# A change to a kernel

A Trainium2 kernel in raw Bass. Each change is traced through the code before it is run; then its result is given, and at the end why.

## The inputs

From the reference program:

~~~python
D_MODEL = 2048
BATCH = 1
SEQ = 512
DEPTH = 2
DEC_BATCH = 8
DEC_SEQ = 1
PAST_LEN = 512
PAGE_SIZE = 128
POOL_WINDOWS = (2, 4, 8, 16)
POOL_W = D_MODEL // 2
POOL_GROUP_W = POOL_W // len(POOL_WINDOWS)
POOL_STATE = max(POOL_WINDOWS) - 1
M_HEADS = 4
M_W = D_MODEL // 2
M_HEAD_DIM = M_W // M_HEADS
M_CHUNK = 64
N_HEADS = 16
HEAD_DIM = D_MODEL // N_HEADS
N_KV = 4
Q_PER_KV = N_HEADS // N_KV
NSA_W = N_HEADS * HEAD_DIM
KV_W = 2 * N_KV * HEAD_DIM
CMP_BLOCK = 32
SEL_BLOCK = 64
SEL_TOPK = 16
WINDOW = 512
ATT_Q_BLOCK = 128
SEL_Q_BLOCK = 64
ROPE_THETA = 10000.0
ATT_SCALE = HEAD_DIM ** -0.5
IN0 = 2 * POOL_W + 5 * M_W + 2 * M_HEADS
IN1 = 2 * NSA_W + 3 * KV_W + 3 * N_HEADS
EPS = 1e-6
kernel_name = 'hybrid_pool_mlstm_nsa_step'
_drawn_inputs = setup_inputs
def setup_inputs(seed: int = 0) -> dict:
    key = jax.random.key(seed)
    ks = jax.random.split(key, 24)
    f32 = jnp.float32
    n_pages = PAST_LEN // PAGE_SIZE
    n_used = DEC_BATCH * n_pages
    n_pool = n_used + (n_used + 3) // 4
    page_table = jax.random.permutation(ks[0], n_pool)[:n_used].reshape(DEC_BATCH, n_pages).astype(jnp.int32)
    win_buf = min(WINDOW, PAST_LEN)
    def nrm(k, shape, scale):
        return jax.random.normal(k, shape, f32) * scale
    b_gate0 = jnp.concatenate([nrm(ks[13], (M_HEADS,), 0.1), 3.0 + nrm(ks[14], (M_HEADS,), 0.5)])
    return {
        'x_prompt': nrm(ks[1], (BATCH, SEQ, D_MODEL), 1.0),
        'x_sample': nrm(ks[2], (DEC_BATCH, DEC_SEQ, D_MODEL), 1.0),
        'state_pool': nrm(ks[3], (DEC_BATCH, POOL_STATE, POOL_W), 1.0),
        'state_mlstm_c': nrm(ks[4], (DEC_BATCH, M_HEADS, M_HEAD_DIM, M_HEAD_DIM), 0.05),
        'state_mlstm_n': nrm(ks[5], (DEC_BATCH, M_HEADS, M_HEAD_DIM), 0.5),
        'state_mlstm_m': nrm(ks[6], (DEC_BATCH, M_HEADS), 1.0),
        'cache_kv_cmp': nrm(ks[7], (n_pool, PAGE_SIZE, 2, N_KV, HEAD_DIM), 1.0),
        'cache_kv_sel': nrm(ks[8], (n_pool, PAGE_SIZE, 2, N_KV, HEAD_DIM), 1.0),
        'cache_kv_win': nrm(ks[9], (DEC_BATCH, win_buf, 2, N_KV, HEAD_DIM), 1.0),
        'page_table': page_table,
        'norm0_g': 1.0 + nrm(ks[10], (D_MODEL,), 0.1),
        'w_in0': nrm(ks[11], (D_MODEL, IN0), D_MODEL ** -0.5),
        'b_gate0': b_gate0,
        'w_pool': nrm(ks[12], (len(POOL_WINDOWS), POOL_GROUP_W, POOL_GROUP_W), POOL_GROUP_W ** -0.5),
        'pool_scale': 1.0 + nrm(ks[15], (POOL_W,), 0.1),
        'mh_norm_g': 1.0 + nrm(ks[16], (M_W,), 0.1),
        'w_out0': nrm(ks[17], (POOL_W + M_W, D_MODEL), (POOL_W + M_W) ** -0.5),
        'norm1_g': 1.0 + nrm(ks[18], (D_MODEL,), 0.1),
        'w_in1': nrm(ks[19], (D_MODEL, IN1), D_MODEL ** -0.5),
        'b_gate1': nrm(ks[20], (3 * N_HEADS,), 0.1),
        'w_out1': nrm(ks[21], (NSA_W, D_MODEL), NSA_W ** -0.5),
        'final_g': 1.0 + nrm(ks[22], (D_MODEL,), 0.1),
    }
def setup_inputs(seed=0):
    import zlib
    import numpy as np
    out = dict(_drawn_inputs(seed))
    spreads = {}
    factors = {'cache_kv_cmp': 4.668, 'cache_kv_sel': 2.693, 'b_gate1': 8.0}
    for name, (base, spread) in spreads.items():
        noise = np.random.default_rng([zlib.crc32(name.encode()), seed]).standard_normal(out[name].shape)
        drawn = base * np.exp(spread * noise) if base else spread * noise
        out[name] = __import__('jax').numpy.asarray(drawn.astype(out[name].dtype))
    for name, factor in factors.items():
        out[name] = (out[name] * factor).astype(out[name].dtype)
    return out
~~~

## The kernel

This version passes the check below. Parts that the changes do not touch are left out, as marked.

~~~python
from contextlib import ExitStack, contextmanager
import numpy as np
import concourse.bass as bass
from concourse import mybir
F32 = mybir.dt.float32
F32R = mybir.dt.float32r
I32 = mybir.dt.int32
ACT = mybir.ActivationFunctionType
ALU = mybir.AluOpType
AX = mybir.AxisListType.X
P = 128
D = 2048
KT = D // P
TP, NS = 512, 8
# ... lines 15 to 17 left out
GH, HD = 4, 256
NH, NKV, DH = 16, 4, 128
QPK = NH // NKV
# ... lines 21 to 23 left out
SCALE = DH ** -0.5
# ... lines 25 to 27 left out
C1_NEG, C1_COS, C1_SIN, C1_CMP, C1_AVG, C1_GM, C1_GS, C1_EX, C1_SEL, C1_PG, C1_HEAD, C1_N = (
# ... lines 29 to 32 left out
def constants():
# ... lines 34 to 47 left out
    c1 = np.zeros((P, C1_N), np.float32)
    c1[:, C1_NEG:C1_NEG + P] = np.where(s[None, :] <= s[:, None], 0.0, NEG)
# ... lines 50 to 53 left out
    c1[:, C1_COS:C1_COS + TA] = np.concatenate([np.cos(ang), np.cos(ang)])
    c1[:, C1_SIN:C1_SIN + TA] = np.concatenate([-np.sin(ang), np.sin(ang)])
    for i in range(NT):
        for n in range(NB):
            c1[:, C1_CMP + i * NB + n] = np.where((n + 1) * 32 - 1 <= i * P + s, 0.0, NEG)
    for n in range(4):
        c1[n * 32:(n + 1) * 32, C1_AVG + 28 + n] = 1.0 / 32
    for c in range(48):
        for x, branch in enumerate((1, 1, 2, 2, 0)):
            if c % 3 == branch:
                c1[c, C1_GM + x * 32 + (c % 12) // 3 * 8:C1_GM + x * 32 + (c % 12) // 3 * 8 + 8] = 1.0
        c1[c, C1_GS + c // 12] = 1.0
    for r in range(P):
        c1[r, C1_EX + r % 4 * 32:C1_EX + r % 4 * 32 + 32] = 1.0 / 32
        c1[r, C1_PG + r // 32] = 1.0
        if r < 64:
            c1[r, C1_HEAD + r // NB] = 1.0
        for half in range(2):
            if r % NS == 4 * half + r // 32:
                c1[r, C1_SEL + 32 * half + r % 32] = 1.0
    for r in range(32):
        for c in range(P):
            c1[64 + r, C1_OWN + c] = 0.0 if c % 32 // 4 == r % NS else NEG
    return cc, c0, c1
class Own:
    def __init__(self, eng, S, name):
        self.eng, self.S, self.name = eng, S, name
        self.base, self.n = {}, {}
    def done(self, name):
        self.n[name] = self.n.get(name, 0) + 1
        self.eng.wait_ge(self.S[name], self.base.get(name, 0) + self.n[name])
    def step(self, ins):
        ins.then_inc(self.S[self.name], 1)
        self.done(self.name)
# ... lines 88 to 111 left out
def trunk(nc, I, O):
    ctx = ExitStack()
    with ctx:
# ... lines 115 to 118 left out
        XY = sb("xy", [P, KT, TA])
        WR = sb("w_raw", [P, 2, KT, P])
        WH = sb("w_hi", [P, 2, KT, P], F32R)
        WL = sb("w_lo", [P, 2, KT, P], F32R)
        CC = sb("c_common", [P, C_COMMON])
        PR = sb("params", [P, 64])
        RS = sb("rstd", [P, TA])
# ... lines 126 to 129 left out
        PS = ctx.enter_context(nc.psum_tensor("ps", [P, 8, 512], F32))
# ... lines 131 to 171 left out
        S1 = scratch([("c1", (C1_N,)), ("bg", (4,)), ("few", (1152,)), ("kT", (2, TA)),
                      ("vr", (2, NT * DH)), ("rs", (3, NT * DH)), ("r1", (TA,)), ("qr", (QPK, TA)), ("qt", (QPK, TA)),
                      ("pr", (4, 512)), ("pt", (2, 512)), ("kcb", (32,)), ("vcT", (QPK, NB)), ("sc", (16, NB)),
                      ("cst", (4, 16)), ("st", (8, 2)), ("gw", (48, NT)), ("kd", (6, NS)), ("zq", (264,)), ("qc", (32,)),
                      ("zs", (QPK, NS)), ("kv", (4, NPG, DH)), ("vw", (512,)),
                      ("on", (3, 32)), ("gdr", (8,)), ("dst", (12,)), ("pnb", (P,))])
# ... lines 178 to 180 left out
        S1["vz"] = few[0:64, 512:1024].rearrange("p (a b) -> p a b", a=QPK)
        S1["vzf"] = few[:, 512:1024].rearrange("p (a b) -> p a b", a=QPK)
        vw = S1["vw"]
        S1["ptd"] = vw[:, 0:256]
        S1["ptc2"] = vw[:, 256:384].rearrange("p (a b) -> p a b", a=NPG)
# ... lines 186 to 190 left out
        HRS, XSG = XR[:, 1], XR[:, 0, 0:KT * NS].rearrange("p (k b) -> p k b", b=NS)
# ... lines 192 to 195 left out
        cosT, sinT = S1["c1"][:, C1_COS:C1_COS + TA], S1["c1"][:, C1_SIN:C1_SIN + TA]
# ... lines 197 to 206 left out
        S = Signals()
# ... lines 208 to 248 left out
        def split_hi(act, own, t):
# ... lines 250 to 253 left out
            nc.scalar.activation(WH[:, t.p, :, n], WR[:, t.p, :, n], ACT.Copy).then_inc(S["w_hi"], 1); own.done("w_hi")
        def split_half(act, own, t, x):
# ... lines 256 to 259 left out
            ins = nc.scalar.activation(WH[:, t.p, k], WR[:, t.p, k], ACT.Copy)
            if x:
                ins.then_inc(S["w_hi"], 1); own.done("w_hi")
        def split_lo(pool, t, n=P):
            pool.wait_ge(S["w_hi"], t.n + 1)
            for k in range(0, KT, 4):
                ins = nc.gpsimd.tensor_tensor(WL[:, t.p, k:k + 4, 0:n], WR[:, t.p, k:k + 4, 0:n],
                                              WH[:, t.p, k:k + 4, 0:n].bitcast(F32), ALU.subtract)
            ins.then_inc(S["w_split"], 1)
# ... lines 269 to 295 left out
        def ps_pair(bank, q=slice(0, P)):
# ... lines 297 to 309 left out
        def norm_dve(dve, own, r, out=None):
# ... lines 311 to 315 left out
        def x0_hi(act, own, k):
            act.wait_ge(S["xt_made"], k + 2)
            x = PS[:, 2 + k % 4, :]
            if k % 2 == 0:
                nc.scalar.activation(XY[:, k, 0:TP], x, ACT.Copy).then_inc(S["xt_act"], 1); own.done("xt_act")
            nc.scalar.activation(HH[:, k, 0:TP], x, ACT.Copy, scale=PR[:, R_G0 + k:R_G0 + k + 1]
# ... lines 322 to 329 left out
        def empty0(dve, t, out, scale=None):
            dve.wait_ge(S["proj_done"], t.n + 1)
            if scale is None:
                ins = nc.vector.tensor_tensor(halves(out), ps2(t), halves(RS[:]), ALU.mult)
            else:
                ins = nc.vector.scalar_tensor_tensor(halves(out), ps2(t), scale, halves(RS[:]), ALU.mult, ALU.mult)
            ins.then_inc(proj_read[t.p], 1)
            dve.wait_ge(proj_read[t.p], t.m + 1)
        def xg_hi(act, own, k):
            nc.scalar.activation(HH[:, k], XY[:, k], ACT.Copy, scale=PR[:, R_G1 + k:R_G1 + k + 1]
# ... lines 340 to 344 left out
        def y_hi(act, own, r, ks, done=None):
            for k in ks:
# ... lines 347 to 350 left out
                nc.scalar.activation(HH[:, k], XY[:, k], ACT.Copy).then_inc(S["y_hi"], 1); own.done("y_hi")
# ... lines 352 to 356 left out
        def out_dve(dve, own, r, base, late=None):
# ... lines 358 to 392 left out
        def out_act(act, own, r, base):
# ... lines 394 to 399 left out
            def weigh(i, j):
                y = XY[:, bass.ds(2 * i + j, 1), :]
                nc.scalar.activation(y, y, ACT.Copy, scale=PR[:, bass.ds(R_GF + 2 * i + j, 1)]
# ... lines 403 to 466 left out
        def _(sp):
# ... lines 468 to 584 left out
            sp.dma_start(S1["c1"], I["c_layer1"]).then_inc(S["consts"], 16)
# ... lines 586 to 661 left out
        def _(pe):
# ... lines 663 to 824 left out
            c1 = S1["c1"]
            def gates():
# ... lines 827 to 830 left out
                M(PS[:, 5, 0:4], lhsT=S1["gd"][:, 0:P], rhs=c1[0:48, C1_GS:C1_GS + 4], start=True, stop=True)
                mm = M(PS[64:96, 6, 0:4], lhsT=S1["gd"][:, P:P + 32], rhs=c1[0:48, C1_GS:C1_GS + 4], start=True, stop=True)
# ... lines 833 to 835 left out
            for g in range(4):
# ... lines 837 to 848 left out
                def turn_keys(b):
# ... lines 850 to 863 left out
                    for pg in range(NPG):
                        mm = M(PS[32 * pg:32 * pg + 32, 4, 0:P], lhsT=c1[:, own_rows:own_rows + 32],
# ... lines 866 to 934 left out
                for jj in range(QPK):
                    mm = M(PS[32 * jj:32 * jj + 32, 7, :], lhsT=S1["kcb"], rhs=qr[:, jj, 0:TP], start=True, stop=True,
                           skip_group_check=True)
                mm.then_inc(S["a_cs"], 1)
                def scores(n):
                    jj, i = n // 4, n % 4
                    for r in range(2):
                        mm = M(PS[:, r, 0:(i + 1) * P], lhsT=qt[:, jj, i * P:(i + 1) * P],
# ... lines 943 to 956 left out
                def values(s):
# ... lines 958 to 960 left out
                    for pg in range(NPG):
                        at = pg % 2 * P + 64 * kind + pg // 2 * 32
                        p = S1["ptc2"][:, pg] if kind == 2 else S1["ptd"][:, at:at + 32]
# ... lines 964 to 968 left out
                def sample_rows(of):
                    for x in of:
                        mm = T(PS[0:NS, 4, (x % 4) * P:(x % 4 + 1) * P], S1["kd"][:, x], ident)
                    mm.then_inc(S["a_rdT"], 1)
                def own_values():
                    for half in range(2):
                        mm = M(PS[:, 4, 384:416], lhsT=S1["vst"][:, half],
                               rhs=c1[:, C1_SEL + 32 * half:C1_SEL + 32 * half + 32],
# ... lines 977 to 983 left out
                pe.wait_ge(S["d_pc"], g + 1)
                pe.wait_ge(S["a_row"], 6 * g + 6)
                M(PS[:, 4, 0:P], lhsT=c1[:, C1_EX:C1_EX + P], rhs=S1["pcz"].rearrange("p a b -> p (a b)"),
                  start=True, stop=True).then_inc(S["d_eT"], 1)
                project(pe, Tile(A_BASE, 10, g, 14), part=(3, 4), bank=2)
                pe.wait_ge(S["d_ptd"], g + 1)
                for n in range(16):
                    jj, i = n // 4, n % 4
# ... lines 992 to 1002 left out
                    cuts = (4, 9, 12, 14, 16) if jj == 0 else (0, 4, 9, 14, 16)
# ... lines 1004 to 1007 left out
                    else:
                        project(pe, Tile(A_BASE, 10 + jj, g, 14), part=(cuts[i], cuts[i + 1]), bank=2,
                                tell=(g == 3 and jj == 3))
# ... lines 1011 to 1017 left out
                    to = 6 + jj % 2
                    if i == 0:
# ... lines 1020 to 1022 left out
                        if jj >= 2:
                            pe.wait_ge(S["a_yz"], 4 * g + jj - 1)
                        M(PS[:, to, :], lhsT=S1["vzf"][:, jj], rhs=few[:, 0:TP], start=True, stop=False,
# ... lines 1026 to 1089 left out
        def _(act):
            A = nc.scalar.activation
# ... lines 1092 to 1101 left out
            A(WH[:, 0, :, 0:32], WR[:, 0, :, 0:32], ACT.Copy)
            A(WH[:, 0, :, 32:36], WR[:, 0, :, 4:8], ACT.Copy).then_inc(S["w_hi"], 1); own.done("w_hi")
            act.wait_ge(S["npt_ready"], 1)
            A(HH[:, :, TP:TA], XSG, ACT.Copy).then_inc(S["xt_act"], 1); own.done("xt_act")
            for k in range(KT):
                x0_hi(act, own, k)
                if k % 2 == 0 and 4 <= k < 12:
# ... lines 1109 to 1111 left out
                    ins = A(WH[:, 1, q], WR[:, 1, q], ACT.Copy)
                    if k == 10:
                        ins.then_inc(S["w_hi"], 1); own.done("w_hi")
# ... lines 1115 to 1118 left out
            A(RTOK[:, 0:5], RTOK[:, 0:5], ACT.Sqrt, scale=1.0 / D, bias=RTOK[:, 5:6]
# ... lines 1120 to 1122 left out
            A(T1R, T1R, ACT.Exp, scale=-1.0).then_inc(S["g_act"], 1); own.done("g_act")
# ... lines 1124 to 1127 left out
            A(MR[:, 512:1024], MR[:, 512:1024], ACT.Exp, scale=-1.0)
# ... lines 1129 to 1140 left out
            for h in range(4):
                def decayed(i):
                    act.wait_ge(S["m_dt"], 4 * h + (i + 1))
                    A(S0["dt"][:, i % 2, 0:TP - i * P], S0["dt"][:, i % 2, 0:TP - i * P], ACT.Exp, scale=-1.0
# ... lines 1145 to 1154 left out
                A(S0["vr"][:, :, 0:HD], PS[:, 6:8, :].rearrange("p a (x e) -> p (a x) e", e=HD), ACT.Copy
# ... lines 1156 to 1161 left out
                A(S0["kr"][:, 0:512].rearrange("p (c e) -> p c e", c=2), PS[:, 4:6, 0:HD], ACT.Copy
                  )
                A(S0["nst"], PS[:, 4:6, HD:HD + 1], ACT.Copy).then_inc(S["m_nst"], 1); own.done("m_nst")
                act.wait_ge(S["m_dec"], h + 1)
                for b in range(NS):
                    A(S0["cb"][:, b], S0["cb"][:, b], ACT.Copy, scale=gbc[:, h, 1024 + b:1025 + b]).then_inc(S["c_sc"], 1); own.done("c_sc")
# ... lines 1168 to 1181 left out
                table(own, ACT.Sqrt)
                act.wait_ge(S["m_var"], h + 1)
                A(HRS, HRS, ACT.Sqrt).then_inc(S["m_sqrt"], 1); own.done("m_sqrt")
                table(own, ACT.Silu)
                act.wait_ge(proj_read[t.p], t.m + 1)
                A(S0["kT"][:, 0], S0["kT"][:, 0], ACT.Silu).then_inc(S["gate_on"], 1); own.done("gate_on")
                t = Tile(M_BASE, 9, h, 10)
                if h == 3:
                    act.wait_ge(S["m_yz"], 8)
                    act.wait_ge(S["pl_y"], 9)
                    y_hi(act, own, 0, range(11))
                if h < 3:
                    split_hi(act, own, t.ahead(2))
                act.wait_ge(proj_read[t.p], t.m + 1)
                A(S0["kT"][:, 1], S0["kT"][:, 1], ACT.Silu).then_inc(S["gate_on"], 1); own.done("gate_on")
            y_hi(act, own, 0, range(11, KT - 2), O0_BASE)
            split_hi(act, own, Tile(M_BASE, 9, 3, 10).ahead(2))
            for j in range(2):
                act.wait_ge(S["m_yz"], 9 + j)
                y_hi(act, own, 0, (KT - 2 + j,), O0_BASE)
            out_act(act, own, 0, O0_BASE)
            act.wait_ge(proj_read[0], (G1_BASE + 1) // 2)
            act.wait_ge(proj_read[1], G1_BASE // 2)
            norm_act(act, own, 1)
            t = Tile(G1_BASE, 0)
            split_hi(act, own, t.ahead(2))
            table(own, ACT.Sigmoid)
            act.wait_ge(proj_read[t.p], t.m + 1)
            act.wait_ge(S["consts"], 16 * 3)
            A(XR[0:48, 0], XR[0:48, 0], ACT.Sigmoid, bias=S1["bg"][0:48, 0:1]).then_inc(S["g1_sg"], 1); own.done("g1_sg")
            kT, qr, qt, pr, pt, vr, rs = (S1[n] for n in ("kT", "qr", "qt", "pr", "pt", "vr", "rs"))
            for g in range(4):
                def rows(x):
                    dst = vr[:, x // 4] if x in (3, 5) else rs[:, x % 4]
                    if x == 4:
                        act.wait_ge(S["row_first"], 16 * g + 16)
                    act.wait_ge(S["a_rowT"], 6 * g + (x + 1))
                    A(dst, PS[:, 4, :], ACT.Copy).then_inc(S["a_row"], 1); own.done("a_row")
                def keys(b):
                    act.wait_ge(S["d_used"], 48 * g + (3 * b + 1))
                    A(pt[:, 0], PS[:, 5, :], ACT.Copy).then_inc(S["d_ka"], 1); own.done("d_ka")
                if g:
                    act.wait_ge(S["d_own"], g)
                for j in range(10):
                    t = Tile(A_BASE, j, g, 14)
                    if g and j == 4:
                        act.wait_ge(S["at_o"], 16 * g)
                    if g and j == 5:
                        act.wait_ge(S["row_out"], 176 * g)
                    if 4 <= j < 8:
                        keys(2 * (j - 4))
                        if j > 4:
                            rows(j - 5)
                        keys(2 * (j - 4) + 1)
                    if j == 9:
                        dst = S1["dst"]
                        table(own, ACT.Exp)
                        act.wait_ge(S["d_nm"], g + 1)
                        A(pr[:, 0, 0:256], PS[:, 6, 0:256], ACT.Exp, bias=dst[:, 1:2], scale=SCALE, accum_out=dst[:, 2:3])
                        A(dst[:, 3:4], PS[:, 5, 0:1], ACT.Exp, bias=dst[:, 1:2], scale=SCALE)
                        A(pr[64:96, 0, 256:256 + P], PS[64:96, 6, 256:256 + P], ACT.Exp, bias=dst[64:96, 7:8],
                          scale=SCALE, accum_out=dst[64:96, 8:9]).then_inc(S["d_exp"], 1); own.done("d_exp")
                    act.wait_ge(S["proj_done"], t.n + 1)
                    if j not in (4, 5, 7, 9):
                        r = {0: 0, 1: 1, 2: 2, 3: 3, 6: 4, 8: 5}[j]
                        if r:
                            act.wait_ge(S["a_rot"], 6 * g + r)
                        A(halves(RS[0:64]), ps2(t, slice(64, 128)), ACT.Copy)
                        A(halves(RS[64:128]), ps2(t, slice(0, 64)), ACT.Copy).then_inc(S["a_sw"], 1); own.done("a_sw")
                    split_hi(act, own, t.ahead(2))
                    if j >= 8:
                        rows(j - 5)
                act.wait_ge(S["a_cs"], g + 1)
                A(pt[:, 1], PS[:, 7, :], ACT.Copy).then_inc(S["a_cst"], 1); own.done("a_cst")
                rows(5)
                def expo(n):
                    L = (n % 4 + 1) * P
                    for r in range(2):
                        act.wait_ge(S["at_nm"], 32 * g + 2 * n + r + 1)
                        A(pr[:, 2 * (n % 2) + r, 0:L], PS[:, r, 0:L], ACT.Exp,
# ... lines 1262 to 1268 stand in the diff
                    L = (n % 4 + 1) * P
                    act.wait_ge(S["at_T"], 16 * g + (n + 1))
                    A(pt[:, 0, 0:L], PS[:, 4, 0:L], ACT.Copy).then_inc(S["at_pta"], 1); own.done("at_pta")
                    if n == 0:
                        act.wait_ge(S["a_ctT"], g + 1)
                        A(S1["ptc"], PS[0:64, 7, :], ACT.Copy).then_inc(S["a_ptc"], 1); own.done("a_ptc")
                    if n < 15:
                        expo(n + 1)
                    if n % 4 == 3:
                        t = Tile(A_BASE, 10 + n // 4, g, 14)
                        table(own, ACT.Silu)
                        act.wait_ge(proj_read[t.p], t.m + 1)
                        z = XR[:, (n // 4) % 2]
                        A(z, z, ACT.Silu).then_inc(S["a_z"], 1); own.done("a_z")
                        if n < 15:
                            table(own, ACT.Exp)
                    if n in (4, 5, 8, 9, 12, 13):
                        split_half(act, own, Tile(A_BASE, 9 + (n + 3) // 4, g, 14).ahead(2) if n % 4 == 0 else
                                   Tile(A_BASE, 9 + (n + 2) // 4, g, 14).ahead(2), n % 4)
                    if g == 3 and n >= 12:
                        y_hi(act, own, 1, (range(0, 2), range(2, 5), range(5, 9), ())[n - 12])
                    if n == 15:
                        split_hi(act, own, Tile(A_BASE, 13, g, 14).ahead(2))
            y_hi(act, own, 1, range(9, 12), O1_BASE)
            act.wait_ge(S["a_ys"], 5)
            act.wait_ge(S["a_yz"], 16)
            y_hi(act, own, 1, range(12, KT), O1_BASE)
            out_act(act, own, 1, O1_BASE)
            rt = S1["cst"][:, 0]
            square_half(act, own, 0)
            act.wait_ge(S["nrm_mm"], 3)
            A(rt[:, 0:2], PS[:, 1, 0:2], ACT.Sqrt, scale=1.0 / D, bias=S1["cst"][:, 1, 0:1]
              ).then_inc(S["nrm_sqrt"], 1); own.done("nrm_sqrt")
            square_half(act, own, 1)
            act.wait_ge(S["nrm_var"], 2)
            for f in range(0, 20, 2):
                i, kk = f // 4, f % 4
                if f == 4:
                    act.wait_ge(S["nrm_mm"], 4)
                    A(rt[:, 2:4], PS[:, 1, 2:4], ACT.Sqrt, scale=1.0 / D, bias=S1["cst"][:, 1, 0:1])
                    A(rt[0:NS, 4:5], PS[0:NS, 1, 4:5], ACT.Sqrt, scale=1.0 / D, bias=S1["cst"][0:NS, 1, 0:1]
                      ).then_inc(S["nrm_sqrt"], 1); own.done("nrm_sqrt")
                if f == 8:
                    act.wait_ge(S["nrm_var"], 3)
                act.wait_ge(S["fin_T"], f + 1)
                q = slice(0, P if i < NT else NS)
                dst = YROW[:, i] if i < NT else YSROW
                A(dst[q, kk * 512:(kk + 1) * 512], PS[q, (4, 5, 6, 2, 7, 0, 3, 1)[f % 8], :], ACT.Copy, scale=rt[q, i:i + 1]).then_inc(S["fin_act"], 1); own.done("fin_act")
        @block.gpsimd
        def _(pool):
            split_lo(pool, Tile(P_BASE, 0))
            with pool.Fori(0, G1_BASE // 2 - 1) as i:
                for j in range(2):
                    split_lo(pool, Tile(2, j, i, 2))
            split_lo(pool, Tile(G1_BASE - 1, 0))
            split_lo(pool, Tile(G1_BASE, 0), 48)
            with pool.Fori(0, (N_TILES - A_BASE) // 2) as i:
                for j in range(2):
                    split_lo(pool, Tile(A_BASE, j, i, 2))
        @block.vector
        def _(dve):
            V = nc.vector
            own = Own(dve, S, "dve_step")
            step = own.step
            dve.sem_inc(S["pl_y"], 1)
            own.done("pl_y")
            dve.sem_inc(S["m_yz"], 2)
            own.done("m_yz")
            own.done("m_yz")
            dve.sem_inc(S["sq_sum"], 2)
            own.done("sq_sum")
            own.done("sq_sum")
            TT, TS, STT, CP = V.tensor_tensor, V.tensor_scalar, V.scalar_tensor_tensor, V.tensor_copy
            def CPR(out, in_):
                return TS(out, in_, 1.0, None, ALU.mult)
            V.memset(GONE, 1.0)
            V.memset(WR[:, 0, :, 8:32], 0.0)
            V.memset(RTOK[:, 0:5], 0.0)
            V.memset(RTOK[:, 5:6], EPS).then_inc(S["gate_on"], 1); own.done("gate_on")
            dve.wait_ge(S["xt_made"], 1)
            step(CP(PR[:], PS[:, 6, 128:192]))
            CP(S0["nT"], PS[:, 6, 192:256].rearrange("p (k b) -> p k b", b=NS))
            step(CP(XY[:, :, TP:TA], PS[:, 6, 0:KT * NS].rearrange("p (k b) -> p k b", b=NS)))
            TT(XSG, XY[:, :, TP:TA], PR[:, R_G0:R_G0 + KT].rearrange("p (k o) -> p k o", o=1).broadcast_to([P, KT, NS]),
# ... lines 1353 to 1355 left out
            ins = TT(WL[:, 0, :, 32:36], WR[:, 0, :, 4:8], WH[:, 0, :, 32:36].bitcast(F32), ALU.subtract)
            ins.then_inc(S["w_split"], 1)
# ... lines 1358 to 1373 left out
            CP(RS[:, 0:TP], PS[:, 4, :])
            step(CP(RS[:, TP:TA], PS[:, 5, 0:NS]))
# ... lines 1376 to 1395 left out
            step(CP(GD[:, 32:33], MR[:, 2 * TP - 1:2 * TP]))
# ... lines 1397 to 1402 left out
            step(CP(S0b["ss"], PS[:, 5, 0:64].rearrange("p (k b) -> p k b", b=NS)))
            dve.wait_ge(S["x_saved"], 16)
            ub, sa, sb_, pl, zt, us = (S0b[n] for n in ("ub", "sa", "sb", "pl", "zt", "us"))
            for g in range(4):
# ... lines 1407 to 1426 left out
                step(CP(S0b["tail"][0:23, g * 256:(g + 1) * 256], PS[0:23, 4, 0:256]))
                if g == 1:
                    dve.wait_ge(S["g_acolT"], 1)
                    CP(S0["acol"].rearrange("p (h i) -> p i h", i=NT), PS[:, 6, 0:16].rearrange("p (i h) -> p i h", h=4)
# ... lines 1431 to 1445 left out
            for h in range(4):
# ... lines 1447 to 1456 left out
                CP(S0["qz"].rearrange("p c (b x) -> p c b x", x=33)[:, :, :, 0], qT[:, :, TP:TA]
# ... lines 1458 to 1463 left out
                CP(kr.rearrange("p (a b) -> p a b", a=2), PS[:, 4:6, :]).then_inc(S["m_kr"], 1); own.done("m_kr")
                dve.wait_ge(S["m_ws"], h + 1)
                for i in range(NT):
                    ins = TS(kr[:, i * HD:(i + 1) * HD], kr[:, i * HD:(i + 1) * HD], S0["ws"][:, i:i + 1], None, ALU.mult)
                ins.then_inc(S["m_kw"], 1); own.done("m_kw")
                for i in range(NT):
# ... lines 1470 to 1479 left out
                    if i == 0:
                        empty0(dve, Tile(M_BASE, 5, h, 10), vT[:, 1])
                        dve.wait_ge(S["m_qc"], h * 4 + 4)
                        CP(S0["qce"], PS[:, 2, 0:HD]).then_inc(S["m_qe"], 1); own.done("m_qe")
                        dve.wait_ge(S["m_rowT"], 3 * h + 3)
                        CP(S0["vdr"][0:NS], PS[0:NS, 1, 0:HD]).then_inc(S["m_vd"], 1); own.done("m_vd")
                    if i == 1:
                        CP(S0["ad"][:, 0:P], pt[:, 0, 0:P])
                        step(TT(S0["ad"][:, P:TP], pt[:, 0, P:TP], pt[:, 1, 0:TP - P], ALU.add))
                        dve.wait_ge(S["m_dec"], h + 1)
                        CP(DEC, PS[:, 3, 0:32]).then_inc(S["m_dev"], 1); own.done("m_dev")
# ... lines 1491 to 1519 left out
                for j in range(2):
                    ins = TT(XY[:, bass.ds(8 + 2 * h + j, 1), 0:TP], PS[:, 6 + j:7 + j, :],
                             S0["ad"].rearrange("p (o t) -> p o t", o=1), ALU.mult)
                ins.then_inc(S["m_y"], 1); own.done("m_y")
# ... lines 1524 to 1531 left out
                CP(S0["nor"], PS[0:NS, 5, 0:HD]).then_inc(S["m_nev"], 1); own.done("m_nev")
# ... lines 1533 to 1548 left out
                for j in range(2):
                    y = XY[:, bass.ds(8 + 2 * h + j, 1), :]
                    ins = STT(y, y, PR[:, bass.ds(R_MH + 2 * h + j, 1)], HRS.rearrange("p (o t) -> p o t", o=1),
                              ALU.mult, ALU.mult)
                step(ins)
# ... lines 1554 to 1578 left out
            c1 = S1["c1"]
            TT(S1["gd"].rearrange("p (x b) -> p x b", b=NS),
               XR[0:48, 0, TP:TA].rearrange("p (o b) -> p o b", o=1).broadcast_to([48, 20, NS]),
               c1[0:48, C1_GM:C1_GM + 160].rearrange("p (x b) -> p x b", b=NS), ALU.mult).then_inc(S["g1_dve"], 1)
            own.done("g1_dve")
            dve.wait_ge(S["g1_T"], 1)
            CP(S1["gw"].rearrange("p c i -> p i c"), PS[:, 4, 0:192].rearrange("p (i c) -> p i c", i=NT))
            CP(S1["gdr"][64:96, 4:8], PS[64:96, 6, 0:4])
            CP(S1["gdr"][:, 0:4], PS[:, 5, 0:4]).then_inc(S["g1_dve"], 1); own.done("g1_dve")
# ... lines 1588 to 1590 left out
            kT, qr, qt, pr, pt, ptc, st, sc, cst, kd, zq, dst, pn, on = (
                S1[n] for n in ("kT", "qr", "qt", "pr", "pt", "ptc", "st", "sc", "cst", "kd", "zq", "dst", "pn", "on"))
            for g in range(4):
                def keys(b):
                    dve.wait_ge(S["d_used"], 48 * g + (3 * b + 2))
                    CP(pt[:, 1], PS[:, 7, :]).then_inc(S["d_kb"], 1); own.done("d_kb")
                    dve.wait_ge(S["d_used"], 48 * g + (3 * b + 3))
                    if b == 0:
                        CP(S1["kmr"], PS[:, 4, 0:P]).then_inc(S["d_km"], 1); own.done("d_km")
                    else:
                        TT(S1["kmr"], S1["kmr"], PS[:, 4, 0:P], ALU.add).then_inc(S["d_km"], 1); own.done("d_km")
                    if b == NS - 1:
                        dve.wait_ge(S["d_mean"], 2 * g + 1)
                        CP(S1["kmT"], PS[:, 7, 0:P]).then_inc(S["d_kmr"], 1); own.done("d_kmr")
                def other_half(c):
                    for k in range(4):
                        at, of = 32 * k, 32 * (k ^ 1)
                        ins = CP(dst[at:at + 32, 5:6], dst[of:of + 32, c:c + 1])
                    step(ins)
                def spread(ap):
                    return ap.rearrange("p (o b) -> p o b", o=1).broadcast_to([P, QPK, NS])
                for j in range(10):
# ... lines 1613 to 1619 left out
                    if j == 8:
# ... lines 1621 to 1623 left out
                        step(TT(fresh, fresh, c1[64:96, C1_OWN:C1_OWN + P], ALU.add))
# ... lines 1625 to 1636 left out
                        TT(dst[64:96, 9:10], dst[64:96, 9:10], S1["gdr"][64:96, bass.ds(g + 4, 1)], ALU.mult)
                        step(TT(dst[:, 2:3], dst[:, 2:3], dst[:, 5:6], ALU.add))
                        TS(pr[64:96, 0, 256:256 + P], pr[64:96, 0, 256:256 + P], dst[64:96, 9:10], None, ALU.mult)
                        step(TT(dst[:, 2:3], dst[:, 2:3], dst[:, 3:4], ALU.add))
                        step(V.reciprocal(dst[:, 4:5], dst[:, 2:3]))
                        step(TT(dst[:, 4:5], dst[:, 4:5], S1["gdr"][:, bass.ds(g, 1)], ALU.mult))
                        step(TT(dst[:, 3:4], dst[:, 3:4], dst[:, 4:5], ALU.mult))
                        TS(S1["pnb"], ones, dst[:, 3:4], None, ALU.mult)
                        TS(pr[:, 0, 0:256], pr[:, 0, 0:256], dst[:, 4:5], None, ALU.mult).then_inc(S["d_pd"], 1)
                        own.done("d_pd")
                    if x in (0, 1, 3, 5):
                        dve.wait_ge(S["proj_done"], t.n + 1)
                        if x >= 3:
                            dve.wait_ge(S["a_rowT"], 6 * g + x // 2)
                        TT(halves(XR[:, (0, 1, None, 0, None, 1)[x]]), ps2(t), halves(r1), ALU.mult
                           ).then_inc(proj_read[t.p], 1)
                        dve.wait_ge(proj_read[t.p], t.m + 1)
                        if x < 2:
                            m = S1["kcb"][:, 0:NB] if x == 0 else cst[:, 0]
                            step(V.tensor_reduce(m, XR[:, x, 0:TP].rearrange("p (n t) -> p n t", t=32), AX, ALU.add))
                            if x == 0:
                                step(TS(m, m, 1.0 / 32, None, ALU.mult))
                            else:
                                step(TS(S1["vcT"], m.rearrange("p (o n) -> p o n", o=1).broadcast_to([P, QPK, NB]),
                                        1.0 / 32, None, ALU.mult))
                        CP(kd[:, x:x + 1], XR[:, (0, 1, None, 0, None, 1)[x]:(1, 2, None, 1, None, 2)[x], TP:TA]
                           ).then_inc(S["a_src"], 1); own.done("a_src")
                    else:
                        r = {0: 0, 1: 1, 2: 2, 3: 3, 6: 4, 8: 5}[j]
                        to = kT[:, r - 4] if r >= 4 else qt[:, r]
                        dve.wait_ge(S["a_sw"], 6 * g + (r + 1))
                        if r < 4:
                            TT(halves(qr[:, r]), ps2(t), halves(r1), ALU.mult)
                        TT(halves(to), ps2(t), halves(cosT), ALU.mult).then_inc(proj_read[t.p], 1)
                        step(TT(RS[:], RS[:], sinT, ALU.mult))
                        dve.wait_ge(proj_read[t.p], t.m + 1)
                        TT(to, to, RS[:], ALU.add).then_inc(S["a_rot"], 1); own.done("a_rot")
                        if r >= 4:
                            CP(kd[:, x:x + 1], kT[:, r - 4:r - 3, TP:TA]).then_inc(S["a_src"], 1); own.done("a_src")
                        if r == 3:
                            CP(S1["qc"].rearrange("p (j b) -> p j b", b=NS), qr[:, :, TP:TA])
                            CP(zq.rearrange("p (b x) -> p b x", x=33)[:, :, 0:32:NS],
                               qt[:, :, TP:TA].rearrange("p j b -> p b j")).then_inc(S["d_z"], 1); own.done("d_z")
                        if r == 5:
                            twice = [P, 2, QPK, NS]
                            for y in range(2):
                                ins = TT(pn[:, 2 * y:2 * y + 2].rearrange("p a (j b) -> p a j b", b=NS),
                                         qt[:, :, TP:TA].rearrange("p (o j) b -> p o j b", o=1).broadcast_to(twice),
                                         kd[:, 2 + 2 * y].rearrange("p (o q b) -> p o q b", o=1, q=1).broadcast_to(twice),
                                         ALU.mult)
                            ins.then_inc(S["d_prod"], 1); own.done("d_prod")
                dve.wait_ge(S["d_pT"], g + 1)
                def maxima(n):
                    i = n % 4
                    for r in range(2):
                        dve.wait_ge(S["at_s"], 32 * g + 2 * n + r + 1)
                        blk = PS[:, r, i * P:(i + 1) * P]
                        step(TT(blk, blk, c1[:, C1_NEG:C1_NEG + P], ALU.add))
                        top = st[:, 2 + n % 2, r:r + 1]
                        step(V.tensor_reduce(top, PS[:, r, 0:(i + 1) * P], AX, ALU.max))
                        TS(st[:, 4 + n % 2, r:r + 1], top, -SCALE, None, ALU.mult).then_inc(S["at_nm"], 1)
                        own.done("at_nm")
                def weight(n):
                    jj, i = n // 4, n % 4
                    for r in range(2):
                        total = st[:, n % 2, r:r + 1]
                        dve.wait_ge(S["at_exp"], 32 * g + 2 * n + r + 1)
                        step(V.reciprocal(total, total))
                        p = pr[:, 2 * (n % 2) + r, 0:(i + 1) * P]
                        TS(p, p, total, S1["gw"][:, 12 * g + 3 * jj + 1 + r, i:i + 1], ALU.mult, ALU.mult
                           ).then_inc(S["at_w"], 1); own.done("at_w")
                def gated(jj):
                    if g == 0 and jj == 0:
                        dve.wait_ge(S["x_saved"], 32)
                    dve.wait_ge(S["at_o"], 16 * g + 4 * jj + 4)
                    dve.wait_ge(S["a_z"], 4 * g + jj + 1)
                    TT(XY[:, 4 * g + jj, 0:TP], PS[:, 6 + jj % 2, :], XR[:, jj % 2, 0:TP], ALU.mult)
                    CP(S1["zs"][:, jj:jj + 1], XR[:, jj % 2:jj % 2 + 1, TP:TA]).then_inc(S["a_yz"], 1)
                    own.done("a_yz")
                maxima(0)
# ... lines 1717 to 1727 stand in the diff
                             PS[:, 7, i * P:(i + 1) * P].rearrange("p (j x) -> p j x", x=32)[:, :, 0:NB],
                             c1[:, C1_CMP + i * NB:C1_CMP + (i + 1) * NB].rearrange("p (o n) -> p o n", o=1
                                                                                    ).broadcast_to([P, QPK, NB]), ALU.add)
                step(ins)
                step(V.tensor_reduce(cst[:, 0], sc, AX, ALU.max))
# ... lines 1733 to 1740 stand in the diff
                             spread(kd[:, 3 + 2 * y]), ALU.mult)
                step(ins)
                dve.wait_ge(S["a_cexp"], g + 1)
                step(V.tensor_reduce(cst[:, 2], sc, AX, ALU.add))
                step(TS(cst[:, 2], cst[:, 2], 1e-30, None, ALU.max))
                step(V.reciprocal(cst[:, 2], cst[:, 2]))
                for jj in range(QPK):
                    ins = TT(cst[:, 3:4].rearrange("p o (i j) -> p o i j", j=QPK)[:, :, :, jj],
                             cst[:, 2:3].rearrange("p o (i j) -> p o i j", j=QPK)[:, :, :, jj],
                             S1["gw"][:, bass.ds(12 * g + 3 * jj, 1), :], ALU.mult)
                step(ins)
                TT(sc, sc, cst[:, 3].rearrange("p (n o) -> p n o", o=1).broadcast_to([P, 16, NB]), ALU.mult
                   ).then_inc(S["a_cp"], 1); own.done("a_cp")
                step(TT(on[:, 2], on[:, 0], on[:, 1], ALU.add))
                for n in range(16):
                    jj, i = n // 4, n % 4
                    L = (i + 1) * P
                    dve.wait_ge(S["at_T"], 16 * g + (n + 1))
                    CP(pt[:, 1, 0:L], PS[:, 5, 0:L]).then_inc(S["at_ptb"], 1); own.done("at_ptb")
                    if n < 15:
                        maxima(n + 1)
                    if n > 0 and i == 0:
                        gated(jj - 1)
                    if n < 15:
                        weight(n + 1)
                    if i == 3:
                        t = Tile(A_BASE, 10 + jj, g, 14)
                        dve.wait_ge(S["proj_done"], t.n + 1)
                        dve.wait_ge(S["a_rowT"], 6 * g + 6)
                        TT(halves(XR[:, jj % 2]), PS[:, 2:4, 0:HALF], halves(r1), ALU.mult).then_inc(proj_read[t.p], 1)
                        dve.wait_ge(proj_read[t.p], t.m + 1)
                    if g == 3 and n == 15:
                        y_lo(dve, own, 1, range(4, 7))
                    if n == 14:
                        dve.wait_ge(S["d_own"], g + 1)
                        TT(on[:, 2], on[:, 2], PS[:, 4, 384:416], ALU.add).then_inc(S["d_vs"], 1); own.done("d_vs")
                    elif n in VALUE_TURNS:
                        half, kind = divmod(n // 2 - 1, 3)
                        vst = S1["vst"][:, half]
                        dve.wait_ge(S["d_used"], 48 * g + (24 + 2 * n))
                        if kind == 0:
                            CP(vst, PS[:, 4, 0:P]).then_inc(S["d_vs"], 1); own.done("d_vs")
                        else:
                            TT(vst, vst, PS[:, 4, 0:P], ALU.add).then_inc(S["d_vs"], 1); own.done("d_vs")
                    if n == 13:
                        dve.wait_ge(S["a_rdT"], 2 * g + 1)
                        CP(S1["rd"], PS[0:NS, 4, 0:4 * P].rearrange("p (a b) -> p a b", b=P)
                           ).then_inc(S["a_rd"], 1); own.done("a_rd")
                    if g == 3 and n in (13, 14):
                        y_lo(dve, own, 1, range(2 * n - 26, 2 * n - 24))
                dve.wait_ge(S["a_rdT"], 2 * g + 2)
                CP(S1["rd2"], PS[0:NS, 4, 0:2 * P].rearrange("p (a b) -> p a b", b=P)
                   ).then_inc(S["a_rd"], 1); own.done("a_rd")
                if g == 3:
                    y_lo(dve, own, 1, range(7, 10))
                gated(3)
                TT(XY[:, bass.ds(4 * g, 4), TP:TA], on[:, 2].rearrange("p (j b) -> p j b", b=NS), S1["zs"], ALU.mult
                   ).then_inc(S["a_ys"], 1); own.done("a_ys")
            y_lo(dve, own, 1, range(10, KT))
            step(V.memset(cst[:, 1, 0:1], EPS))
            out_dve(dve, own, 1, O1_BASE)
            dve.wait_ge(proj_read[0], N_TILES // 2)
            rt = S1["cst"][:, 0]
            last_half(dve, own, 0)
            dve.wait_ge(S["nrm_sqrt"], 3)
            V.reciprocal(rt[:, 0:2], rt[:, 0:2]).then_inc(S["nrm_var"], 1); own.done("nrm_var")
            last_half(dve, own, 1)
            for f in range(1, 20, 2):
                i, kk = f // 4, f % 4
                if f == 5:
                    dve.wait_ge(S["nrm_sqrt"], 4)
                    V.reciprocal(rt[0:NS, 4:5], rt[0:NS, 4:5])
                    V.reciprocal(rt[:, 2:4], rt[:, 2:4]).then_inc(S["nrm_var"], 1); own.done("nrm_var")
                dve.wait_ge(S["fin_T"], f + 1)
                q = slice(0, P if i < NT else NS)
                d = YROW[:, i] if i < NT else YSROW
                TS(d[q, kk * 512:(kk + 1) * 512], PS[q, (4, 5, 6, 2, 7, 0, 3, 1)[f % 8], :], rt[q, i:i + 1], None, ALU.mult
                   ).then_inc(S["fin_dve"], 1); own.done("fin_dve")
_INS = ["x_prompt", "x_sample", "state_pool", "state_mlstm_c", "state_mlstm_n", "state_mlstm_m", "cache_kv_cmp",
        "cache_kv_sel", "cache_kv_win", "page_table", "norm0_g", "w_in0", "b_gate0", "w_pool", "pool_scale",
        "mh_norm_g", "w_out0", "norm1_g", "w_in1", "b_gate1", "w_out1", "final_g"]
_OUTS = [("y_prompt", (1, TP, D)), ("y_sample", (NS, 1, D)), ("pool_p", (1, 15, 1024)), ("pool_s", (NS, 15, 1024)),
         ("c_p", (1, GH, HD, HD)), ("c_s", (NS, GH, HD, HD)), ("n_p", (1, GH, HD)), ("n_s", (NS, GH, HD)),
         ("m_p", (1, GH)), ("m_s", (NS, GH)),
         ("kvc_p", (1, TP, 2, NKV, DH)), ("kvc_s", (NS, 1, 2, NKV, DH)),
         ("kvs_p", (1, TP, 2, NKV, DH)), ("kvs_s", (NS, 1, 2, NKV, DH)),
         ("kvw_p", (1, 512, 2, NKV, DH)), ("kvw_s", (NS, 512, 2, NKV, DH))]
def kernel(**inputs):
    import numpy as _np
    import concourse.bacc as _bacc
    from concourse import mybir as _mybir
    from concourse.bass_utils import run_bass_kernel_spmd as _run
    nc = _bacc.Bacc("TRN2", target_bir_lowering=False, num_devices=1,
                     dynamic_dma_scratch_size=256)
    arrays, ins, outs = {}, {}, {}
    for name in _INS:
# ... lines 1837 to 1839 left out
    for name, a in arrays.items():
        ins[name[3:]] = nc.dram_tensor(name, a.shape, _mybir.dt.from_np(a.dtype), kind="ExternalInput").ap()
    for name, shape in _OUTS:
        outs[name] = nc.dram_tensor(f"out_{name}", shape, _mybir.dt.float32, kind="ExternalOutput").ap()
    trunk(nc, ins, outs)
    r = _run(nc, [arrays], core_ids=[0])
    return tuple(r.results[0][f"out_{name}"] for name, _ in _OUTS)
~~~

## The check

Each version is built for the chip and then run in the instruction-level simulator with its race detector on. The run must end, and the outputs must be finite and agree with the reference within bounds. A version can fail by a data race, a semaphore race, a deadlock, NaN or inf, wrong values, a read of memory that it has not written, or a refusal by the build. The simulator fills memory that was never written with NaN and refuses most reads of bytes that still belong to an earlier tile.

## Change 1, to the kernel above

~~~diff
--- before.py
+++ after.py
@@ -1262,7 +1262,13 @@
                           bias=S1["st"][:, 4 + n % 2, r:r + 1], scale=SCALE,
                           accum_out=S1["st"][:, n % 2, r:r + 1]).then_inc(S["at_exp"], 1); own.done("at_exp")
                 act.wait_ge(S["d_pT"], g + 1)
+                A(S1["ptd"], PS[:, 5, 0:256], ACT.Copy)
                 expo(0)
+                act.wait_ge(S["d_eT"], g + 1)
+                A(S1["ptc2"].rearrange("p a b -> p (a b)"), PS[:, 4, 0:128], ACT.Copy).then_inc(S["d_ptd"], 1)
+                own.done("d_ptd")
+                for jj in range(QPK):
+                    A(S1["vz"][:, jj], PS[0:64, 6, 384:512], ACT.Copy, scale=S1["c1"][0:64, C1_HEAD + jj:C1_HEAD + jj + 1])
                 act.wait_ge(S["a_cin"], g + 1)
                 A(S1["sc"], S1["sc"], ACT.Exp).then_inc(S["a_cexp"], 1); own.done("a_cexp")
                 for n in range(16):
@@ -1717,11 +1723,7 @@
                 TT(S1["pcz"], PS[:, 5:6, 256:288].broadcast_to([P, NPG, 32]),
                    c1[:, C1_PG:C1_PG + NPG].rearrange("p (a o) -> p a o", o=1).broadcast_to([P, NPG, 32]), ALU.mult
                    ).then_inc(S["d_pc"], 1); own.done("d_pc")
-                CP(S1["ptd"], PS[:, 5, 0:256])
                 weight(0)
-                dve.wait_ge(S["d_eT"], g + 1)
-                CP(S1["ptc2"].rearrange("p a b -> p (a b)"), PS[:, 4, 0:128]).then_inc(S["d_ptd"], 1)
-                own.done("d_ptd")
                 dve.wait_ge(S["a_csT"], g + 1)
                 for i in range(NT):
                     ins = TT(sc[:, 4 * i:4 * i + 4],
@@ -1733,8 +1735,6 @@
                 step(TS(cst[:, 1], cst[:, 0], -SCALE, 1.0e20, ALU.mult, ALU.min))
                 STT(sc, sc, SCALE, cst[:, 1].rearrange("p (n o) -> p n o", o=1).broadcast_to([P, 16, NB]),
                     ALU.mult, ALU.add).then_inc(S["a_cin"], 1); own.done("a_cin")
-                TT(S1["vz"], PS[0:64, 6:7, 384:512].broadcast_to([64, QPK, P]),
-                   c1[0:64, C1_HEAD:C1_HEAD + QPK].rearrange("p (a o) -> p a o", o=1).broadcast_to([64, QPK, P]), ALU.mult)
                 for y in range(2):
                     ins = TT(on[:, y].rearrange("p (j b) -> p j b", b=NS),
                              PS[:, 6, 320 + 32 * y:352 + 32 * y].rearrange("p (j b) -> p j b", b=NS),
~~~

### Trace

1. Hunks in order.
- ACT hunk: after `act.wait_ge(S["d_pT"], g + 1)` ACT copies `PS[:, 5, 0:256]` to `ptd`. After `expo(0)` it waits `d_eT`, copies `PS[:, 4, 0:128]` to `ptc2` and increments `d_ptd`. Four ACT copies then make `vz` from `PS[0:64, 6, 384:512]`, scaled by `C1_HEAD + jj`.
- DVE hunk one: the `ptd` copy, the `d_eT` wait, the `ptc2` copy and the `d_ptd` increment go.
- DVE hunk two: the broadcast multiply that made `vz` goes.

2. Operands. ACT may read and write SBUF and read PSUM. `ptd` is `vw[:, 0:256]`, 256 columns both sides; `ptc2` flattened is 4*32 = 128. Each `vz[:, jj]` is [64,128], equal to its source. The scale is a [64,1] fp32 pointer starting at partition 0, the form already used with `gbc` and `PR`. The old product was source times column `C1_HEAD + jj`; the new one is the same, so values match. `Copy` is called among Exp work throughout, for instance `pt[:, 0, 0:L]` between two `expo` calls, so no table change is implied.

3. Does `d_ptd` still count correctly? One increment per g: values 1, 2, 3, 4. PE waits `g + 1`; the ACT `own` counts the same 1 to 4. No DVE increment remains. The last `own.done` gives 4. Closed by `own.done("d_ptd")` on the sole producer.

4. Does `d_ptd` cover `ptd` as well? `ptd` is issued before `expo(0)`. `expo(0)` ends with `own.done("at_exp")`, a wait on a completion that follows the copy in a strict FIFO engine. The `ptc2` increment comes later still. PE's `values` reads of both follow `pe.wait_ge(S["d_ptd"], g + 1)`.

5. Can a cycle form? ACT in `expo(0)` needs `at_nm` 32g+1 and 32g+2, given by DVE in `maxima(0)`, which stands before `pcz`. DVE then issues `pcz` with `d_pc`; PE meets `d_pc` and `a_row` 6g+6, the latter from ACT's `rows(5)` ahead of this code. PE increments `d_eT`; ACT increments `d_ptd`; PE enters its loop. DVE `weight(0)` needs only `at_exp`, given before ACT waits `d_eT`. ACT's next wait, `a_cin`, needs DVE after `a_csT`; DVE no longer waits on `d_eT`. For g = 0, 2 and 3 the order is the same. No cycle is printed.

6. PSUM overwrite. Bank 5 columns 0:256 and bank 4 columns 0:128 are reused by the loop's transposes, behind `d_ptd`. Between `d_pc` and `d_ptd` PE writes bank 4 (the `d_eT` product) and banks 2 and 3 (projection). ACT reads bank 4 only after `d_eT`. This closes for the printed lines.

7. Are `vz` reads by PE ordered? The matmul uses `vzf[:, jj]` and `few[:, 0:TP]` as its rhs. Its waits (lines 1020 to 1022) are left out. `ptc` is filled by ACT from bank 7 at n = 0 and increments `a_ptc`, after all four `vz` copies in ACT order, with several `own` waits between. If that rhs is guarded by `a_ptc`, `vz` is too; that `ptc` lies in `few[:, 0:TP]` is in omitted lines. The bank 6 overwrite by this same matmul then has the same guard.

8. Is the `vz` source ready? The old read came after `a_csT`; the new one comes after `d_eT`. The matmul that writes bank 6 columns 384:512 is omitted. `d_eT` covers it if PE issues it before the `C1_EX` matmul, since matmuls complete in program order. The printed loop shows no such later producer, but this stays unproved.

9. Reuse of `vz` across g: readers at jj = 3 of the previous g precede its last `at_o`, and ACT waits `at_o` 16*g at j = 4. For g = 1 that is 16. `vw` holds `ptd` and `ptc2`; ACT waits `d_own` g at the start of g, after the previous value products. Closed.

10. Can ACT and DVE meet in one bank? `ptd` reads bank 5 columns 0:256 while DVE `pcz` reads 256:288. DVE's `maxima(0)` lies between `d_pT` and `pcz`, but no wait orders the two reads. Likewise ACT's `vz` reads and DVE's `on` reads share bank 6. Both are read against read. The Trainium skill's PSUM page says such simultaneous reads can collide on the chip. No data dependency exists between them; whether the simulator's detector reports read pairs is not shown. This suspicion stays open.

11. Weighing. Values, counts and progress hold. The riskiest new access is the `vz` read of bank 6, covered by `act.wait_ge(S["d_eT"], g + 1)` if its producer precedes that matmul. Next is the unordered read pair on bank 5, which would show as a bank conflict. Neither is a certain failure, so a pass is forecast, with a data race as the alternative.

Verdict before the run: it passes the check (chance of passing: 69 in 100).

### Result

The version failed with a data race.

~~~text
PsumBankConflict: PSUM bank conflict (core 0): DVE READ(ps) and the earlier Activation READ(ps) both use PSUM bank 5, partitions 0-31, and nothing orders them: the earlier instruction is Activation instruction #320 and engine DVE is only synchronized with Activation instructions through #315.
Prior Instruction I-19317 : ACT Activation wait:S[d_pT]>=1 out=[dt.float32@scratch_set+17240:[[18060, 128], [1, 256]]] in=[dt.float32@ps_set+2560:[[4096, 128], [1, 256]], 0, 1, 0] func=ActivationFunctionType.Copy 
Current Instruction I-22278 : DVE TensorTensor wait:S[at_nm]>=2 out=[dt.float32@scratch_set+17624:[[18060, 128], [1, 128]]] in=[dt.float32@ps_set+2816:[[4096, 128], [0, 4], [1, 32]], dt.float32@scratch_set+1676:[[18060, 128], [1, 4], [0, 32]]] op=AluOpType.mult  update:S[d_pc]++1
~~~

## Trying a fix

Step 10 found it: Activation #320 is the `ptd` copy, I-22278 the `pcz` multiply, on bank 5; DVE is synchronized only through #315. Order is needed: `d_eT` follows `d_pc`, so it serves `ptd`. Bank 6 needs `vz` before `on`; `a_cexp` supplies that.

~~~diff
--- before.py
+++ after.py
@@ -1263,12 +1263,12 @@
                           accum_out=S1["st"][:, n % 2, r:r + 1]).then_inc(S["at_exp"], 1); own.done("at_exp")
                 act.wait_ge(S["d_pT"], g + 1)
-                A(S1["ptd"], PS[:, 5, 0:256], ACT.Copy)
                 expo(0)
                 act.wait_ge(S["d_eT"], g + 1)
+                A(S1["ptd"], PS[:, 5, 0:256], ACT.Copy)
                 A(S1["ptc2"].rearrange("p a b -> p (a b)"), PS[:, 4, 0:128], ACT.Copy).then_inc(S["d_ptd"], 1)
                 own.done("d_ptd")
+                act.wait_ge(S["a_cin"], g + 1)
                 for jj in range(QPK):
                     A(S1["vz"][:, jj], PS[0:64, 6, 384:512], ACT.Copy, scale=S1["c1"][0:64, C1_HEAD + jj:C1_HEAD + jj + 1])
-                act.wait_ge(S["a_cin"], g + 1)
                 A(S1["sc"], S1["sc"], ACT.Exp).then_inc(S["a_cexp"], 1); own.done("a_cexp")
                 for n in range(16):
@@ -1736,4 +1736,5 @@
                 STT(sc, sc, SCALE, cst[:, 1].rearrange("p (n o) -> p n o", o=1).broadcast_to([P, 16, NB]),
                     ALU.mult, ALU.add).then_inc(S["a_cin"], 1); own.done("a_cin")
+                dve.wait_ge(S["a_cexp"], g + 1)
                 for y in range(2):
                     ins = TT(on[:, y].rearrange("p (j b) -> p j b", b=NS),
@@ -1741,5 +1742,4 @@
                              spread(kd[:, 3 + 2 * y]), ALU.mult)
                 step(ins)
-                dve.wait_ge(S["a_cexp"], g + 1)
                 step(V.tensor_reduce(cst[:, 2], sc, AX, ALU.add))
                 step(TS(cst[:, 2], cst[:, 2], 1e-30, None, ALU.max))
~~~

ACT's `ptd` read now follows `pcz` through `d_pc` and `d_eT`, still ahead of the `d_ptd` increment. The `vz` reads stand between `a_cin` and `a_cexp`, the `on` reads after `a_cexp`, so banks 5 and 6 are ordered. No count changes, and `a_cexp` needs nothing from `on`, so no cycle arises. The left-out PE waits before the `vzf` product remain the risk; likely they cover the later copies, so a pass is favoured. Chance of passing: 83 in 100.

The patched version passed the check.

The run confirms the order on banks 5 and 6 together; no hunk ran alone, and the patched version was not run on a chip. The patch cures the fault and keeps all copies on ACT. It gives up `ptd` ahead of `expo(0)` and `d_eT`, where by the printed code a wait on `d_pc` would have ordered it too, the overlap of `vz` with DVE's `sc` work, and that of the `on` products with ACT's Exp.

## Why change 1 failed

The bank rule decides this case. It comes from the skill's PSUM page and from the message: two engines may not use one bank and 32-partition quadrant unordered, reads against reads and disjoint columns included. Before the change each pair of reads stood on DVE.

A chip is exposed: the page measured `PSUM_COLLISION` and wrong read data for overlapping ScalarE and VectorE reads. Whether these reads overlap in time was not run.

The trace in hindsight. Step 10 found both pairs, then left them open: "whether the simulator's detector reports read pairs is not shown". The PSUM page includes reads against reads and disjoint columns, and step 10 had already noted that "no wait orders the two reads". Together these made a fault, not an open question.

The printed code pointed to it. The only waits printed for DVE between `d_pT` and `pcz` are on `at_s` and on DVE's own semaphores, while ACT's first printed increment after the copy, `at_exp`, is waited on by DVE only later, in `weight(0)`. The lines that raise `at_s` are left out; the message confirms that they bring no order with the copy.

Step 11 then ranked the `vz` data-readiness question above the pair and called neither "a certain failure". Step 6 closed PSUM overwrite by PE only, so it did not cover this sharing. The patched version orders both pairs. It also reads the `vz` source only after `a_cin`, which DVE raises after its `a_csT` wait, so its pass does not settle step 8's doubt about `d_eT` alone. No message names the bank 6 pair.

To carry over. When a PSUM access moves from one engine to another, list every access that any other engine makes to that bank and quadrant, reads and other columns included, and find the chain of waits that orders each against the moved access. For those left on the old engine, the bank rule did not apply before, since one engine made both accesses, and it does now.
